# A change to a kernel

A Trainium2 kernel in Tile. Each change is traced through the code before it is run; then its result is given, and at the end why.

## The reference

~~~python
import numpy as np
def setup_inputs():
    batch, seq, dim = 32, 1024, 2048
    return {
        "grad_output": np.random.randn(batch, seq, dim).astype(np.float32),
    }
def reference(grad_output: np.ndarray) -> np.ndarray:
    return np.sum(grad_output, axis=(0, 1)).astype(np.float32)
import numpy as _np_drawn
_drawn = setup_inputs
def setup_inputs():
    _np_drawn.random.seed(23049383)
    return _drawn()
~~~

## The kernel

This version passes the check below.

~~~python
from contextlib import ExitStack
import concourse.bass as bass
import concourse.tile as tile
from concourse import mybir
from concourse._compat import with_exitstack
P = 128
ROWS = 8
RING = 3
GROUPS = 4
RIGHT = 512
@with_exitstack
def kernel_body(
    ctx: ExitStack,
    tc: tile.TileContext,
    grad_output: bass.AP,
    out: bass.AP,
):
    nc = tc.nc
    fp32 = mybir.dt.float32
    D = out.shape[-1]
    flat = grad_output.rearrange("b s d -> (b s) d")
    R = flat.shape[0]
    assert R % (P * ROWS) == 0
    n_tiles = R // (P * ROWS)
    left = D - RIGHT
    lw, rw = left // GROUPS, RIGHT // GROUPS
    G = P // GROUPS
    io = ctx.enter_context(tc.tile_pool(name="io", bufs=RING))
    const = ctx.enter_context(tc.tile_pool(name="const", bufs=1))
    psum = ctx.enter_context(
        tc.tile_pool(name="psum", bufs=1, space=bass.MemoryType.PSUM)
    )
    ones = const.tile([P, G], fp32)
    nc.vector.memset(ones[:], 1.0)
    accl = psum.tile([P, 512], fp32, tag="accl", name="accl")
    accr = psum.tile([P, 512], fp32, tag="accr", name="accr")
    resl = const.tile([P, lw], fp32)
    resr = const.tile([P, rw], fp32)
    n_rows = (n_tiles - 1) + ROWS
    seen = {"l": 0, "r": 0}
    def add_left(row):
        seen["l"] += 1
        for g in range(GROUPS):
            nc.tensor.matmul(
                accl[g * G : (g + 1) * G, :lw],
                lhsT=ones[:],
                rhs=row[:, g * lw : (g + 1) * lw],
                start=seen["l"] == 1,
                stop=seen["l"] == n_rows,
                tile_position=(0, g * G),
            )
    def add_right(row):
        seen["r"] += 1
        for g in range(GROUPS):
            nc.tensor.matmul(
                accr[g * G : (g + 1) * G, :rw],
                lhsT=ones[:],
                rhs=row[:, left + g * rw : left + (g + 1) * rw],
                start=seen["r"] == 1,
                stop=seen["r"] == n_rows,
                tile_position=(0, g * G),
            )
    for i in range(n_tiles - 1):
        T = io.tile([P, ROWS * D], fp32, tag="T", name=f"t{i}")
        src = flat[i * P * ROWS : (i + 1) * P * ROWS].rearrange(
            "(p m) d -> p (m d)", p=P
        )
        nc.sync.dma_start(out=T[:], in_=src)
        m = ROWS // 2
        while m >= 1:
            nc.vector.tensor_tensor(
                out=T[:, : m * D],
                in0=T[:, : m * D],
                in1=T[:, m * D : 2 * m * D],
                op=mybir.AluOpType.add,
            )
            m //= 2
        add_left(T[:, :D])
        add_right(T[:, :D])
    T = io.tile([P, ROWS * D], fp32, tag="T", name="tail")
    base = (n_tiles - 1) * P * ROWS
    for r in range(ROWS):
        src = flat[base + r * P : base + (r + 1) * P]
        row = T[:, r * D : (r + 1) * D]
        if r < ROWS - 1:
            nc.sync.dma_start(out=row, in_=src)
        else:
            nc.sync.dma_start(out=row[:, :left], in_=src[:, :left])
            nc.sync.dma_start(out=row[:, left:], in_=src[:, left:])
        add_left(row)
        add_right(row)
    nc.scalar.copy(out=resl[:], in_=accl[:, :lw])
    nc.scalar.dma_start(
        out=out[:left].rearrange("(g w) -> g w", g=GROUPS), in_=resl[::G, :]
    )
    nc.vector.tensor_copy(out=resr[:], in_=accr[:, :rw])
    nc.sync.dma_start(
        out=out[left:].rearrange("(g w) -> g w", g=GROUPS), in_=resr[::G, :]
    )
_INS = ['grad_output']
_OUTS = [((2048,), 'float32')]
def kernel(**inputs):
    import numpy as _np
    import concourse.bacc as _bacc
    import concourse.tile as _tile
    from concourse import mybir as _mybir
    from concourse.bass_utils import run_bass_kernel_spmd as _run
    nc = _bacc.Bacc("TRN2", target_bir_lowering=False, num_devices=1)
    arrays, args = {}, []
    for name in _INS:
        a = _np.ascontiguousarray(inputs[name])
        if a.dtype.kind in "iu":
            a = a.astype(_np.int64)
        arrays[f"in_{name}_dram"] = a
        args.append(nc.dram_tensor(f"in_{name}_dram", a.shape, _mybir.dt.from_np(a.dtype), kind="ExternalInput").ap())
    for i, (shape, dtype) in enumerate(_OUTS):
        dt = _mybir.dt.from_np(_np.dtype(dtype))
        args.append(nc.dram_tensor(f"out_{i}_dram", shape, dt, kind="ExternalOutput").ap())
    with _tile.TileContext(nc) as tc:
        kernel_body(tc, *args)
    r = _run(nc, [arrays], core_ids=[0])
    got = tuple(r.results[0][f"out_{i}_dram"] for i in range(len(_OUTS)))
    return got[0]
~~~

## The check

Each version is built for the chip and then run in the instruction-level simulator with its race detector on. The run must end, and the outputs must be finite and agree with the reference within bounds. A version can fail by a data race, a semaphore race, a deadlock, NaN or inf, wrong values, a read of memory that it has not written, or a refusal by the build. The simulator fills memory that was never written with NaN and refuses most reads of bytes that still belong to an earlier tile. Tile gives a tile its slot at its first write; tiles of one tag take their slots in the order in which the code first writes them, while other ready work may be reordered; a deadlock over slots is found when the kernel is built.

## Change 1, to the kernel above

~~~diff
--- before.py
+++ after.py
@@ -6,8 +6,10 @@
 P = 128
 ROWS = 8
 RING = 3
+KEEP = 2
 GROUPS = 4
 RIGHT = 512
+FILL = 24
 @with_exitstack
 def kernel_body(
     ctx: ExitStack,
@@ -21,82 +23,141 @@
     flat = grad_output.rearrange("b s d -> (b s) d")
     R = flat.shape[0]
     assert R % (P * ROWS) == 0
-    n_tiles = R // (P * ROWS)
+    n_bulk = R // (P * ROWS) - 1
     left = D - RIGHT
     lw, rw = left // GROUPS, RIGHT // GROUPS
     G = P // GROUPS
-    io = ctx.enter_context(tc.tile_pool(name="io", bufs=RING))
-    const = ctx.enter_context(tc.tile_pool(name="const", bufs=1))
+    W = ROWS * D
+    io = ctx.enter_context(tc.tile_pool(name="io", bufs=1))
     psum = ctx.enter_context(
         tc.tile_pool(name="psum", bufs=1, space=bass.MemoryType.PSUM)
     )
-    ones = const.tile([P, G], fp32)
-    nc.vector.memset(ones[:], 1.0)
-    accl = psum.tile([P, 512], fp32, tag="accl", name="accl")
-    accr = psum.tile([P, 512], fp32, tag="accr", name="accr")
-    resl = const.tile([P, lw], fp32)
-    resr = const.tile([P, rw], fp32)
-    n_rows = (n_tiles - 1) + ROWS
-    seen = {"l": 0, "r": 0}
-    def add_left(row):
-        seen["l"] += 1
+    ring = io.tile([P, RING * W], fp32, name="ring")
+    ones = io.tile([P, G], fp32, name="ones")
+    zero = io.tile([P, 512], fp32, name="zero")
+    resl = io.tile([P, lw], fp32, name="resl")
+    resr = io.tile([P, rw], fp32, name="resr")
+    accl = psum.tile([P, 512], fp32, name="accl")
+    accr = psum.tile([P, 512], fp32, name="accr")
+    full = [tc.alloc_semaphore(f"full{s}") for s in range(RING)]
+    tail = [tc.alloc_semaphore(f"tail{r}") for r in range(ROWS + 1)]
+    cons = tc.alloc_semaphore("cons")
+    folded = tc.alloc_semaphore("folded")
+    free = tc.alloc_semaphore("free")
+    summed = tc.alloc_semaphore("summed")
+    copied = tc.alloc_semaphore("copied")
+    stored = tc.alloc_semaphore("stored")
+    def add_left(row, start=False, stop=False):
         for g in range(GROUPS):
-            nc.tensor.matmul(
+            ins = nc.tensor.matmul(
                 accl[g * G : (g + 1) * G, :lw],
                 lhsT=ones[:],
                 rhs=row[:, g * lw : (g + 1) * lw],
-                start=seen["l"] == 1,
-                stop=seen["l"] == n_rows,
+                start=start,
+                stop=stop,
                 tile_position=(0, g * G),
+                skip_group_check=True,
             )
-    def add_right(row):
-        seen["r"] += 1
+        return ins
+    def add_right(row, start=False, stop=False):
         for g in range(GROUPS):
-            nc.tensor.matmul(
+            ins = nc.tensor.matmul(
                 accr[g * G : (g + 1) * G, :rw],
                 lhsT=ones[:],
                 rhs=row[:, left + g * rw : left + (g + 1) * rw],
-                start=seen["r"] == 1,
-                stop=seen["r"] == n_rows,
+                start=start,
+                stop=stop,
                 tile_position=(0, g * G),
+                skip_group_check=True,
             )
-    for i in range(n_tiles - 1):
-        T = io.tile([P, ROWS * D], fp32, tag="T", name=f"t{i}")
-        src = flat[i * P * ROWS : (i + 1) * P * ROWS].rearrange(
-            "(p m) d -> p (m d)", p=P
-        )
-        nc.sync.dma_start(out=T[:], in_=src)
-        m = ROWS // 2
-        while m >= 1:
-            nc.vector.tensor_tensor(
-                out=T[:, : m * D],
-                in0=T[:, : m * D],
-                in1=T[:, m * D : 2 * m * D],
-                op=mybir.AluOpType.add,
-            )
-            m //= 2
-        add_left(T[:, :D])
-        add_right(T[:, :D])
-    T = io.tile([P, ROWS * D], fp32, tag="T", name="tail")
-    base = (n_tiles - 1) * P * ROWS
-    for r in range(ROWS):
-        src = flat[base + r * P : base + (r + 1) * P]
-        row = T[:, r * D : (r + 1) * D]
-        if r < ROWS - 1:
-            nc.sync.dma_start(out=row, in_=src)
-        else:
-            nc.sync.dma_start(out=row[:, :left], in_=src[:, :left])
-            nc.sync.dma_start(out=row[:, left:], in_=src[:, left:])
+        return ins
+    def add_row(row, whole=True):
         add_left(row)
-        add_right(row)
-    nc.scalar.copy(out=resl[:], in_=accl[:, :lw])
-    nc.scalar.dma_start(
-        out=out[:left].rearrange("(g w) -> g w", g=GROUPS), in_=resl[::G, :]
-    )
-    nc.vector.tensor_copy(out=resr[:], in_=accr[:, :rw])
-    nc.sync.dma_start(
-        out=out[left:].rearrange("(g w) -> g w", g=GROUPS), in_=resr[::G, :]
-    )
+        return add_right(row)
+    with tc.tile_critical():
+        for i in range(n_bulk):
+            s = i % RING
+            if i >= RING:
+                nc.sync.wait_ge(free, i - RING + 1)
+            nc.sync.dma_start(
+                out=ring[:, s * W : (s + 1) * W],
+                in_=flat[i * P * ROWS : (i + 1) * P * ROWS].rearrange(
+                    "(p m) d -> p (m d)", p=P
+                ),
+            ).then_inc(full[s], 16)
+        s = n_bulk % RING
+        nc.sync.wait_ge(free, n_bulk - RING + 1)
+        base = n_bulk * P * ROWS
+        rows = [ring[:, s * W + r * D : s * W + (r + 1) * D] for r in range(ROWS)]
+        for r in range(ROWS):
+            src = flat[base + r * P : base + (r + 1) * P]
+            if r < ROWS - 1:
+                nc.sync.dma_start(out=rows[r], in_=src).then_inc(tail[r], 16)
+            else:
+                nc.sync.dma_start(out=rows[r][:, :left], in_=src[:, :left]).then_inc(
+                    tail[r], 16
+                )
+                nc.sync.dma_start(out=rows[r][:, left:], in_=src[:, left:]).then_inc(
+                    tail[r + 1], 16
+                )
+        nc.vector.memset(ones[:], 1.0)
+        nc.vector.memset(zero[:], 0.0).then_inc(cons, 1)
+        def fold(s):
+            nc.vector.wait_ge(full[s], 16).then_inc(full[s], -16)
+            m = ROWS // 2
+            while m >= KEEP:
+                ins = nc.vector.tensor_tensor(
+                    out=ring[:, s * W : s * W + m * D],
+                    in0=ring[:, s * W : s * W + m * D],
+                    in1=ring[:, s * W + m * D : s * W + 2 * m * D],
+                    op=mybir.AluOpType.add,
+                )
+                m //= 2
+            ins.then_inc(folded, 1)
+        with nc.vector.Fori(0, n_bulk // RING):
+            for s in range(RING):
+                fold(s)
+        for i in range(n_bulk // RING * RING, n_bulk):
+            fold(i % RING)
+        nc.tensor.wait_ge(cons, 1)
+        add_left(zero, start=True) if False else None
+        for g in range(GROUPS):
+            nc.tensor.matmul(accl[g * G : (g + 1) * G, :lw], lhsT=ones[:], rhs=zero[:, :lw],
+                             start=True, stop=False, tile_position=(0, g * G), skip_group_check=True)
+        for g in range(GROUPS):
+            nc.tensor.matmul(accr[g * G : (g + 1) * G, :rw], lhsT=ones[:], rhs=zero[:, :rw],
+                             start=True, stop=False, tile_position=(0, g * G), skip_group_check=True)
+        def sum_fold(s):
+            nc.tensor.wait_ge(folded, 1).then_inc(folded, -1)
+            for r in range(KEEP):
+                ins = add_row(ring[:, s * W + r * D : s * W + (r + 1) * D])
+            ins.then_inc(free, 1)
+        with nc.tensor.Fori(0, n_bulk // RING):
+            for s in range(RING):
+                sum_fold(s)
+        for r in range(ROWS - 1):
+            nc.tensor.wait_ge(tail[r], 16)
+            add_row(rows[r])
+            if r == ROWS - 3:
+                for i in range(n_bulk // RING * RING, n_bulk):
+                    sum_fold(i % RING)
+        nc.tensor.wait_ge(tail[ROWS - 1], 16)
+        add_left(rows[ROWS - 1], stop=True).then_inc(summed, 1)
+        nc.tensor.wait_ge(tail[ROWS], 16)
+        add_right(rows[ROWS - 1], stop=True).then_inc(summed, 1)
+        nc.scalar.wait_ge(summed, 1)
+        nc.scalar.copy(out=resl[:], in_=accl[:, :lw]).then_inc(copied, 1)
+        nc.scalar.wait_ge(copied, 1)
+        nc.scalar.dma_start(
+            out=out[:left].rearrange("(g w) -> g w", g=GROUPS), in_=resl[::G, :]
+        ).then_inc(stored, 16)
+        nc.vector.wait_ge(summed, 2)
+        nc.vector.tensor_copy(out=resr[:], in_=accr[:, :rw]).then_inc(cons, 1)
+        nc.sync.wait_ge(cons, 2)
+        nc.sync.dma_start(
+            out=out[left:].rearrange("(g w) -> g w", g=GROUPS), in_=resr[::G, :]
+        ).then_inc(stored, 16)
+        nc.sync.wait_ge(stored, 32)
 _INS = ['grad_output']
 _OUTS = [((2048,), 'float32')]
 def kernel(**inputs):
~~~

### Trace

1. The diff, hunk by hunk.
- Constants: `KEEP = 2` and `FILL = 24`; `FILL` is never used.
- Allocation: `n_bulk = 32768/1024 - 1 = 31`, `W = 16384`. One pool `io` with `bufs=1` holds `ring` [128, 3W], `ones`, new `zero` [128, 512], `resl`, `resr`. `accl` and `accr` stay one PSUM bank each. New semaphores: `full0..2`, `tail0..8`, `cons`, `folded`, `free`, `summed`, `copied`, `stored`.
- `add_left`/`add_right`: `start` and `stop` become arguments, `skip_group_check=True` is added, the last matmul is returned.
- Body: everything moves into `tc.tile_critical()` with hand-written waits. Sync issues the loads, VectorE folds in a `Fori`, TensorE seeds from `zero` and sums in a `Fori`, then the tail, copies and stores follow.

2. What went with the removed blocks. In the old body Tile generated every wait: load to fold, fold to fold, fold to matmul, matmul to slot reuse, matmul to copy, copy to store. The new code places its own `wait_ge` and `then_inc` inside the critical section, so each of these edges needs a printed line.

3. SBUF space per partition. `ring` 3 × 16384 × 4 = 196608, `ones` 128, `zero` 2048, `resl` 384 × 4 = 1536, `resr` 128 × 4 = 512. Total 200832 bytes against about 208 KiB = 212992. More than 11 KiB remain.

4. Loads and slot reuse. Load i goes to slot `i % 3`. For i = 3 the wait is `free >= 1`, for i = 15 `free >= 13`, for i = 30 `free >= 28`. `free` rises by one on the last matmul of each `sum_fold`. The Trainium skill, "TensorE: Matmul & The Clock Gate", states that matmuls start and end in program order, so that increment covers all 16 matmuls of the tile. Tile i−3 is therefore summed before load i overwrites its slot. Its fold finished earlier, through `folded`. The tail uses slot `31 % 3 = 1` and waits `free >= 29`, which means tiles 0 to 28 are summed; tile 28 was the last user of slot 1.

5. `full[s]`. Could two loads fill one count? Load i+3 is issued only after `free` shows tile i summed. That follows `folded`, which follows `wait_ge(full[s], 16).then_inc(full[s], -16)` on VectorE. So each `full[s]` runs 0, 16, 0 with one load in flight. Each `tail[r]` has a single DMA.

6. The fold, run by hand for s = 0. First trip, m = 4: out and `in0` are columns 0 to 8191, `in1` is 8192 to 16383. Then `m //= 2` gives m = 2, and `2 >= KEEP` holds. Second trip: out and `in0` are 0 to 4095, `in1` is 4096 to 8191. Then m = 1 and the loop ends. `ins.then_inc(folded, 1)` lands on the second add only.

7. Is the second add ordered after the first? It reads columns 0 to 8191, exactly what the first add writes. The first add carries no `then_inc`, since `ins` is overwritten, and no `wait_ge` stands between the two. The Trainium skill, "VectorE: DVE Perf Modes", warns that the drain after an op does not make a same-engine read-after-write safe. It measured stale reads between consecutive ops without a semaphore, and names a semaphore or an intervening op as what removes them. Neither is present here: the two adds are direct neighbours on the queue. This is an unordered write and read of `ring`, in every fold, starting with tile 0.

8. `folded`. TensorE runs `wait_ge(folded, 1).then_inc(folded, -1)` while VectorE may run up to three tiles ahead. Trace: fold 0 raises it to 1, fold 1 may raise it to 2 before TensorE takes one off. By count the k-th pass needs k increments, so the data of tile k−1 is folded. But VectorE's increment for tile 1 is not ordered with TensorE's wait and decrement for tile 0: the only back edge is `free`, three tiles later. This is a second suspect, of the semaphore kind. It first arises with the second increment, after both adds of fold 0 have been issued.

9. Constants and seeding. `memset(ones)` has no increment; `memset(zero)` carries `then_inc(cons, 1)`, and TensorE waits `cons >= 1` before reading both. `ones` is thus covered only through its neighbour on the VectorE queue, whose completion signal comes from the later instruction. The two write different tiles, so no hazard lies between them. The line `add_left(zero, start=True) if False else None` emits nothing. The seeds read `zero[:, :384]` and `zero[:, :128]`, both within the written 512 columns. Each `start=True` matmul writes partitions 32g to 32g+31, one quadrant of its bank; the Trainium skill, "PSUM — Partial Sum Buffer", states that groups in different quadrants of a bank are independent. All later matmuls have `start=False` and add onto 0.

10. Counts and progress. `n_bulk // RING = 10` trips cover tiles 0 to 29 in slots 0, 1, 2. The remainder is tile 30, slot 0. VectorE folds it after its loop. TensorE sums it at `r == 5`, after tail rows 0 to 5. Load 30 needs `free >= 28` and the tail needs 29; the TensorE loop alone delivers 30, so no cycle forms. Sum check: after two adds, row 0 holds rows 0+4+2+6 and row 1 holds 1+5+3+7; `range(KEEP)` sums both. The tail adds 8 unfolded rows of 128. All 31 × 1024 + 1024 = 32768 rows are counted once.

11. The end. `summed >= 1` follows the last write to `accl`; ScalarE reads `accl` while TensorE writes `accr`, a different bank. VectorE waits `summed >= 2` for `accr`. `copied >= 1` orders the ScalarE copy before its DMA. `cons >= 2` needs both the memset and the copy to `resr`. `stored >= 32` needs both stores in full. The operands are legal: fp32 PSUM reads on ScalarE and VectorE, SBUF sources for the DMAs.

12. Builder matters. The definitions of `Fori`, `alloc_semaphore` and a negative `then_inc` on a wait are not printed, and the Trainium skill does not say how they are checked; nothing is concluded from them.

13. Weighing. Space, slot reuse, values and progress close. Two faults remain. The read-after-write between the two adds in `fold` has no wait on any schedule and is met in the fold of tile 0, before `folded` is ever incremented. The unordered increments of `folded` come later. The forecast is a data race on `ring` between the m = 4 and m = 2 adds, with a semaphore race on `folded` as the next candidate.

Verdict before the run: it fails with a data race (chance of passing: 10 in 100).

### Result

The version failed with a data race.

~~~text
RaceCondition: Single-core race (core 0)
READ(ring_61) without proper synchronization with prior op WRITE(ring_61) which is DVE instruction #3, but this READ is only synchronized with DVE instructions through #0.
Prior Instruction I-147 : DVE TensorTensor out=[dt.float32@ring_61_set:[[49152, 128], [1, 8192]]] in=[dt.float32@ring_61_set:[[49152, 128], [1, 8192]], dt.float32@ring_61_set+8192:[[49152, 128], [1, 8192]]] op=AluOpType.add 
Current Instruction I-148 : DVE TensorTensor out=[dt.float32@ring_61_set:[[49152, 128], [1, 4096]]] in=[dt.float32@ring_61_set:[[49152, 128], [1, 4096]], dt.float32@ring_61_set+4096:[[49152, 128], [1, 4096]]] op=AluOpType.add  update:S[folded]++1
~~~

## Trying a fix

Step 7 found this: `WRITE(ring_61)`, DVE #3, is I-147, the m = 4 add, and `READ(ring_61)` is I-148, the m = 2 add carrying `S[folded]++1`. The read is synchronized only through #0. A completion increment and wait between the adds can supply the order.

~~~diff
--- before.py
+++ after.py
@@ -43,4 +43,5 @@
     tail = [tc.alloc_semaphore(f"tail{r}") for r in range(ROWS + 1)]
     cons = tc.alloc_semaphore("cons")
+    halved = tc.alloc_semaphore("halved")
     folded = tc.alloc_semaphore("folded")
     free = tc.alloc_semaphore("free")
@@ -114,4 +115,7 @@
                 )
                 m //= 2
+                if m >= KEEP:
+                    ins.then_inc(halved, 1)
+                    nc.vector.wait_ge(halved, 1).then_inc(halved, -1)
             ins.then_inc(folded, 1)
         with nc.vector.Fori(0, n_bulk // RING):
~~~

The m = 4 add raises `halved` on completion, and VectorE takes it back to 0 before the m = 2 add, so the count balances in every trip. The open risk is `folded` from step 8. Its later increments are ordered after the earlier ones on VectorE, now also through `halved`, so they should not race with TensorE's wait although they are not ordered after it. Space is unchanged. Chance of passing: 80 in 100.

The patched version passed the check.

The run confirms the cause: with the two adds of each fold ordered through `halved`, the check passes; the patched version was not run on a chip. The patch cures the fault, because the m = 2 add now starts only after the m = 4 add has completed.

## Why change 1 failed

The rule that decides the case is in the Trainium skill, "VectorE: DVE Perf Modes": order on one queue does not make a same-engine read-after-write safe. Before the change the chained adds stood outside a critical section, where Tile generated the waits.

On a chip the unordered pair breaks a stated rule, but harm is not settled: I-148 reaches the columns written last only at its own end, and this shape was not run there.

The trace in hindsight. Step 7 decided it. Step 13 goes too far with "Two faults remain": the runs show the fault of step 7 alone, and step 8 had named only a suspect. Step 8's second suspect weighs only whether a later increment of `folded` is ordered with TensorE's wait. An increment that a wait for at least a count did not count is also safe when it is ordered after the increments that were counted. In the patched version the later increments of `folded` are ordered after the earlier ones on VectorE, `wait_ge(folded, 1).then_inc(folded, -1)` stands unchanged, and the checker accepts it. The pass likewise shows that the checker accepts `ones` being covered by the increment on `memset(zero)`, which step 9 rested on queue neighbourhood without a cited rule, and that the build takes `Fori` and the negative `then_inc` left open in step 12.

To carry over. When chained VectorE ops move into `tc.tile_critical()` with hand-written waits, check each op that reads what an earlier op on the same queue wrote for a wait or an explicit drain that covers the completion of that earlier op; a `then_inc` on the last op of the chain does not order the earlier pairs.
